# A change to a kernel

A Trainium2 kernel in raw Bass. Each change is traced through the code before it is run; then its result is given, and at the end why.

## The inputs

From the reference program:

~~~python
D_MODEL = 1024
BATCH = 1
SEQ = 512
DEPTH = 1
HEAD_DIM = 64
N_HEADS = 8
N_KV_HEADS = 2
GROUP = N_HEADS // N_KV_HEADS
WINDOW = 128
BLOCK = 128
ATTN_SCALE = HEAD_DIM ** -0.5
ATTN_WIDTH = N_HEADS * HEAD_DIM
KV_WIDTH = N_KV_HEADS * HEAD_DIM
CONV_GROUPS = 8
CONV_WIDTH = CONV_GROUPS * 64
CONV_K = 3
IN_WIDTH = ATTN_WIDTH + 2 * KV_WIDTH + 3 * CONV_WIDTH + 2 * D_MODEL
D_FF = 2816
FFN_CONV_K = 3
NORM_EPS = 1e-5
DEPTH_2 = 2
CHUNK = 64
MIX_WIDTH = D_MODEL
ATT_HEADS = 8
ATT_HEAD_DIM = 64
ATT_WIDTH = ATT_HEADS * ATT_HEAD_DIM
LEFT_CHUNKS = 8
BAND = (LEFT_CHUNKS + 1) * CHUNK
REL_CLIP = 256
RET_HEADS = 4
RET_HEAD_DIM = 128
RET_WIDTH = RET_HEADS * RET_HEAD_DIM
SPLIT_WIDTHS = (ATT_WIDTH, ATT_WIDTH, ATT_WIDTH, ATT_WIDTH,
                RET_WIDTH, RET_WIDTH, RET_WIDTH, RET_WIDTH)
IN_WIDTH_2 = sum(SPLIT_WIDTHS)
EPS = 1e-6
ROPE_BASE = 10000.0
NEG_INF = -1e30
_drawn_inputs = setup_inputs
def setup_inputs(seed=0):
    out = dict(first_inputs(seed))
    for name, value in second_inputs(seed + 1).items():
        if name != "x":
            out[name + "_2"] = value
    return out
def setup_inputs(seed=0):
    import zlib
    import numpy as np
    out = dict(_drawn_inputs(seed))
    spreads = {}
    factors = {'sinks': 7.599, 'ffn_norm': 2.922, 'rel_bias_2': 8.0, 'final_gain_2': 2.867}
    for name, (base, spread) in spreads.items():
        noise = np.random.default_rng([zlib.crc32(name.encode()), seed]).standard_normal(out[name].shape)
        drawn = base * np.exp(spread * noise) if base else spread * noise
        out[name] = __import__('jax').numpy.asarray(drawn.astype(out[name].dtype))
    for name, factor in factors.items():
        out[name] = (out[name] * factor).astype(out[name].dtype)
    return out
~~~

## The kernel

This version passes the check below. Parts that the changes do not touch are left out, as marked.

~~~python
from contextlib import ExitStack
import numpy as np
import concourse.bass as bass
from concourse import mybir
F32 = mybir.dt.float32
F32R = mybir.dt.float32r
I32 = mybir.dt.int32
ALU = mybir.AluOpType
ACT = mybir.ActivationFunctionType
P = 128
SEQ = 512
NB = SEQ // P
D = 1024
KT = D // P
D_FF = 2816
FT = D_FF // P
BAND = 639
MASKED = -1e30
NO_MAX = -3e38
EPS1, EPS2 = 1e-5, 1e-6
RET_HEADS, RET_DIM = 4, 128
FF_PASSES = FT // 2
IN1, BRANCH, OUT1, UP, DOWN = 0, 34, 42, 50, 94
IN2, OUT2, LAYER_UNITS = 116, 148, 40
UNITS = IN2 + 2 * LAYER_UNITS
LAYERS = 2
IN1_TILES = [0, 1, 2, 3, 4, 5, 6, 7, 10, 11, 14, 15, 8, 9, 12, 13, 16, 17] + list(range(18, 34))
VALUE_UNITS = 8
VALUE_COLUMNS = (1024, 3072)
IN2_PANELS = [256 * i for i in (0, 2, 1, 3, 8, 10, 9, 11, 6, 7, 14, 15)]
KEY_UNITS = (10, 11, 14, 15)
ROTATED_TILES = ("q0", "q1", "k0", "k1", "q2", "q3", "k2", "k3")
DOWN_ORDER = [0, 2, 1, 3, 4, 6, 5, 7]
# ... lines 34 to 46 stand in the diff
FIRST_UNITS = 4
def main_bank(u):
    if FIRST_UNITS <= u < FIRST_UNITS + 3:
        return u
    if ATT1 <= u < ATT1 + len(ROUNDS1) + 3:
        return (u - ATT1) % 3
    layer_unit = (u - IN2) % LAYER_UNITS
    if u >= IN2 and THREE_FIRST <= layer_unit < THREE_FIRST + THREE_UNITS:
        return (layer_unit - THREE_FIRST) % 3
    return u % 4
def last_use(u):
    return max((v for v in range(u) if main_bank(v) == main_bank(u)), default=None)
def emptied(u):
    return u + 1 if u < DOWN else u - IN2 + DOWN + 8 + 1
N_CONSTS = 2 + RET_HEADS * STATES
def shape_constants():
    c = np.arange(P)[None, :]
    p = np.arange(P)[:, None]
    table = np.zeros((P, RET_HEADS * SEQ + N_CONSTS), np.float32)
    for h in range(RET_HEADS):
        log_g = np.log1p(-(2.0 ** (-5.0 - h)))
        decay = np.exp(np.abs(c - p) * log_g) * RET_DIM ** -0.5
        decay[(p >= 64) & (c < 64)] = 0.0
        table[:, h * SEQ:h * SEQ + P] = decay
        table[:, h * SEQ + P:(h + 1) * SEQ] = np.exp((np.arange(P, SEQ) - MIDDLE) * log_g)
        keys = np.exp((MIDDLE - P * np.arange(STATES)[None, :] - p) * log_g) * RET_DIM ** -0.5
        table[:, RET_HEADS * SEQ + 2 + STATES * h:RET_HEADS * SEQ + 2 + STATES * (h + 1)] = keys
    inv = 1.0 / (np.float32(10000.0) ** np.linspace(0.0, 1.0, 64, dtype=np.float32))
    table[:, RET_HEADS * SEQ] = np.concatenate([inv, inv]).astype(np.float32)
    table[:, RET_HEADS * SEQ + 1] = np.where(np.arange(P) < 64, -1.0, 1.0)
    return table
def two_pi_parts(scale):
    rest, parts = 2 * np.pi * scale, []
    for _ in range(5):
        unit = 2.0 ** (np.floor(np.log2(rest)) - 8)
        part = np.floor(rest / unit) * unit
        parts.append(float(part))
        rest -= part
    return parts
def two_blocks_kernel(
    nc, x, mix_norm, w_in, b_in, sinks, conv_w, w_attn_branch, w_conv_branch, w_out, ffn_norm, w_up,
    ffn_conv_w, w_down, final_norm, positions_2, norm_gain_2, w_in_2, w_out_2, rel_bias_2,
    final_gain_2, out,
):
    constants = nc.inline_tensor(shape_constants(), name="shape_constants")
    constants = constants if isinstance(constants, bass.AP) else constants.ap()
    band_rows = nc.dram_tensor("band_rows", (16, BAND + 1), F32, kind="Internal").ap()
    base = (nc.sbuf_base + 63) // 64 * 64
    K = 1024
    placed = [base]
    def keep(name, shape, dt):
# ... lines 98 to 164 left out
    blocks_turned = at("blocks_turned", [P, 4, SEQ], F32, 80)
# ... lines 166 to 205 left out
    def turned1(n):
        return (both_sums, late_gates)[n % 2]
    def turned2(n):
        return (both_sums, before_decay, both_sums, rel_parts[0], rel_parts[1])[n]
    def part_at(n, half):
        return P * (2 * (n % 2) + half)
    def mixed_columns(n, step):
        return slice((2 * (n % 2) + step) * P, (2 * (n % 2) + step + 1) * P)
# ... lines 214 to 225 left out
    def spans(steps, blocks):
        at, placed = 0, []
        for t, b in steps:
            width = P * len(blocks(b))
            placed.append((t, b, blocks(b), slice(at, at + width)))
            at += width
        return placed
    rounds1 = [spans(steps, lambda b: list(range(max(b - 1, 0), b + 1))) for steps in ROUNDS1]
    rounds2 = [spans(steps, lambda b: list(range(b + 1))) for steps in ROUNDS2]
# ... lines 235 to 245 left out
    def sem(name):
        return nc.alloc_semaphore(name)
    piece_loaded = [[sem(f"piece_loaded{i}{j}") for j in range(2)] for i in range(2)]
    half_hi = sem("half_hi")
    half_lo = sem("half_lo")
    x_loaded = [sem(f"x_loaded{i}") for i in range(4)]
    mix_loaded = sem("mix_loaded")
    vec_loaded = sem("vec_loaded")
    raw_loaded = [sem("raw_loaded0"), sem("raw_loaded1")]
    bias_loaded = sem("bias_loaded")
    band_stored = sem("band_stored")
    rel_loaded = sem("rel_loaded")
    const_loaded = sem("const_loaded")
    out_stored = sem("out_stored")
    hi_ready = sem("hi_ready")
    lo_ready = sem("lo_ready")
    unit_done = sem("unit_done")
    bank_empty = sem("bank_empty")
    mean_ready = sem("mean_ready")
    ident_ready = sem("ident_ready")
    vec_turned = sem("vec_turned")
    cols_ready = sem("cols_ready")
    x_turned = sem("x_turned")
    h_ready = sem("h_ready")
    band_ready = sem("band_ready")
    x_hi_ready = sem("x_hi_ready")
    x_ready = sem("x_ready")
    sq_ready = sem("sq_ready")
    sq_added = sem("sq_added")
    final_added = sem("final_added")
    norm_summed = sem("norm_summed")
    norm_inverted = sem("norm_inverted")
    root_ready = sem("root_ready")
    diagonal_ready = sem("diagonal_ready")
    factor_spread = sem("factor_spread")
    factor_ready = sem("factor_ready")
    decay_loaded = sem("decay_loaded")
    pos_loaded = sem("pos_loaded")
    biased = sem("biased")
    v_turned = sem("v_turned")
    value_rows_done = sem("value_rows_done")
    v_ready = sem("v_ready")
    conv_made = sem("conv_made")
    conv_hi_ready = sem("conv_hi_ready")
    conv_ready = sem("conv_ready")
    scored = sem("scored")
    peaked = sem("peaked")
    peak_ready = sem("peak_ready")
    exp_ready = sem("exp_ready")
    probs_ready = sem("probs_ready")
    sinks_less = sem("sinks_less")
    sinks_exp = sem("sinks_exp")
# ... lines 298 to 303 stand in the diff
    attn_ready = sem("attn_ready")
    gate_ready = sem("gate_ready")
    merge_made = sem("merge_made")
    merged_hi_ready = sem("merged_hi_ready")
    merged_ready = sem("merged_ready")
    conv_started = sem("conv_started")
    up_made = sem("up_made")
    silu_ready = sem("silu_ready")
    g_made = sem("g_made")
    g_hi_ready = sem("g_hi_ready")
    g_ready = sem("g_ready")
    swap_ready = sem("swap_ready")
    straight_ready = sem("straight_ready")
    rotated = sem("rotated")
    ret_scored = sem("ret_scored")
    ret_decayed = sem("ret_decayed")
    ret_k_turned = sem("ret_k_turned")
    ret_k_ready = sem("ret_k_ready")
    ret_q_ready = sem("ret_q_ready")
    ret_state_made = sem("ret_state_made")
    ret_state_ready = sem("ret_state_ready")
    ret_mixed = sem("ret_mixed")
    ret_read = sem("ret_read")
    ret_squared = sem("ret_squared")
    ret_inverted = sem("ret_inverted")
    ret_root_ready = sem("ret_root_ready")
    ret_scaled = sem("ret_scaled")
    ret_turned = sem("ret_turned")
    ret_normed = sem("ret_normed")
    y_made = sem("y_made")
    y_hi_ready = sem("y_hi_ready")
    y_ready = sem("y_ready")
    angle_ready = sem("angle_ready")
    rotary_ready = sem("rotary_ready")
    masked = sem("masked")
    gain_loaded = sem("gain_loaded")
    h_turned = sem("h_turned")
    h_copied = sem("h_copied")
    rows_done = sem("rows_done")
    left_added = sem("left_added")
    left_gained = sem("left_gained")
    left_ready = sem("left_ready")
    right_added = sem("right_added")
    right_squared = sem("right_squared")
    right_ready = sem("right_ready")
    row_inverted = sem("row_inverted")
    row_root = sem("row_root")
    vector_step = sem("vector_step")
    scalar_step = sem("scalar_step")
    pool_step = sem("pool_step")
    class Steps:
        def __init__(self, engine, semaphore):
            self.engine, self.semaphore, self.n = engine, semaphore, 0
            self.counts = {}
        def then(self, instruction):
            self.n += 1
            instruction.then_inc(self.semaphore, 1)
        def settle(self):
            self.engine.wait_ge(self.semaphore, self.counts.get(self.n, self.n))
        def enter_pass(self, passes_before, per_pass):
            self.first = self.n
            self.counts = {self.n + j: self.engine.snap(passes_before * per_pass + (self.n + j))
                           for j in range(1, per_pass + 1)}
        def leave_loop(self, passes):
            self.n, self.counts = self.first + passes * (self.n - self.first), {}
    def snapped(engine, values):
        return [v if isinstance(v, int) else engine.snap(v) for v in values]
    def pass_taps(j, i):
        return taps[:].rearrange("p (j g i c) -> p j g i c", j=3, g=2, c=2)[:, j, :, bass.ds(i, 1), :]\
            .rearrange("p j g i c -> p j g (i c)")
    def tile_rows(w, k0, kn, c0, cn):
        return w[k0 * P:(k0 + kn) * P, c0:c0 + cn].rearrange("(k p) c -> p k c", p=P)
    ROWS = IN2 + LAYER_UNITS * (LAYERS - 1) + 32
    TURN_H = 3
# ... lines 378 to 384 stand in the diff
        if in_rows(u):
            return raw[:, u // 2 % 2, 4 * (u % 2):4 * (u % 2) + 4, :].rearrange("p r (a c) -> p (r a) c", a=2)
        return raw[:, u // 2 % 2, :, (u % 2) * P:(u % 2 + 1) * P]
    def weight_rows(u, k):
        return [w[:, u % 4, 4 * (k % 2):4 * (k % 2) + 4, :].rearrange("p r c -> p (r c)")
                for w in (w_hi, w_lo)]
    block_cm = nc.Block()
    block = block_cm.__enter__()
    @block.sync
    def _(sp):
        moves = [((ATT1_SLOTS[r] + 16) / 8, r, turned1(r // 2)) for r in range(0, len(ROUNDS1), 2)]
        for layer in range(LAYERS):
            moves += [(IN2 + LAYER_UNITS * layer + (ATT2_SLOTS[r] + 16) / 8,
                       len(ROUNDS1) + len(ROUNDS2) * layer + r, turned2(r // 2)) for r in range(0, len(ROUNDS2), 2)]
        def move_blocks(n, turned):
            sp.wait_ge(probs_turned, 2 * n + 4)
            if n >= 4:
# ... lines 402 to 409 stand in the diff
                move_blocks(r, turned)
        def panel(n, first, second):
            moves_before(n)
            if n >= 2:
                sp.wait_ge(lo_ready, 2 * n - 2)
            load(n % 2, first, second)
        def load(slot, first, second):
            sp.dma_start(raw[:, slot, 0:4, :], first).then_inc(raw_loaded[slot], 16)
            sp.dma_start(raw[:, slot, 4:8, :], second).then_inc(raw_loaded[slot], 16)
        def projection(n, w, c0):
            panel(n, tile_rows(w, 0, 4, c0, 256), tile_rows(w, 4, 4, c0, 256))
        def x_chunk(c):
            sp.dma_start(x_rows[:, :, 256 * c:256 * c + 256],
                         x[0, :, 256 * c:256 * c + 256].rearrange("(b p) d -> p b d", p=P))\
                .then_inc(x_loaded[c], 16)
        def small_loads():
            rows = lambda v: v.rearrange("(t p) -> t p", p=P)
            sp.dma_start(vec_rows[C_BIN:C_FFN, :], rows(b_in[0])).then_inc(vec_loaded, 16)
            sp.dma_start(vec_rows[C_FFN:C_FIN, :], rows(ffn_norm[0])).then_inc(vec_loaded, 16)
            sp.dma_start(vec_rows[C_FIN:C_GAIN, :], rows(final_norm)).then_inc(vec_loaded, 16)
            sp.dma_start(vec_rows[C_GAIN:C_FGAIN, :],
                          norm_gain_2.rearrange("l (t p) -> (l t) p", p=P)).then_inc(vec_loaded, 16)
            sp.dma_start(vec_rows[C_FGAIN:C_CONV, :], rows(final_gain_2)).then_inc(vec_loaded, 16)
            sp.dma_start(vec_rows[C_CONV:N_COLS, :],
                          conv_w[0].rearrange("j (t p) -> (j t) p", p=P)).then_inc(vec_loaded, 16)
            sp.dma_start(tap_rows[:], ffn_conv_w[0].rearrange("j (t c) -> (j t) c", c=P)
                          .rearrange("(a p) c -> p a c", a=2)).then_inc(vec_loaded, 16)
            sp.dma_start(sink_cols[:], sinks.to_broadcast((P, 8))).then_inc(vec_loaded, 16)
            sp.dma_start(bias_rows[:], rel_bias_2.rearrange("l h r -> (l h) r")).then_inc(bias_loaded, 16)
            sp.dma_start(consts[:], constants[:, RET_HEADS * SEQ:])\
                .then_inc(const_loaded, 16)
        FIRST_PIECES = ((0, 2), (2, 2), (4, 4))
        def first_panel(i, piece):
            k, n = FIRST_PIECES[piece]
            rows = tile_rows(w_in[0], k, n, IN1_TILES[2 * i] * P, 256)
            sp.dma_start(raw[:, i, k:k + n, :], rows)\
                .then_inc(piece_loaded[i][piece] if piece < 2 else raw_loaded[i], 16)
        x_chunk(0)
        first_panel(0, 0)
        first_panel(1, 0)
        x_chunk(1)
        first_panel(0, 1)
        first_panel(1, 1)
        x_chunk(2)
        first_panel(0, 2)
        first_panel(1, 2)
        x_chunk(3)
        small_loads()
        for i in range(2, 17):
            projection(i, w_in[0], IN1_TILES[2 * i] * P)
            if i == 6:
                sp.wait_ge(band_ready, 1)
                sp.dma_start(band_rows, band[:]).then_inc(band_stored, 16)
# ... lines 463 to 467 left out
        with sp.Fori(0, FF_PASSES) as i:
            counts = snapped(sp, [4 * i + UP - 2, 4 * i + UP])
            columns = snapped(sp, [256 * i, 256 * i + D_FF])
            for part in range(2):
                halves = [w_up[0][512 * j:512 * j + 512, bass.ds(columns[part], 256)]
                          .rearrange("(k p) c -> p k c", p=P) for j in range(2)]
                sp.wait_ge(lo_ready, counts[part])
                load((UP // 2 + part) % 2, *halves)
        for i in range(11):
            pair = []
            for j in (2 * i, 2 * i + 1):
                half, k = j // 11, 2 * (j % 11)
                rows = tile_rows(w_down[0], k, 2, 512 * half, 512)
                pair.append(rows.rearrange("p k (c n) -> p k c n", c=2))
            n = DOWN // 2 + i
            sp.wait_ge(lo_ready, 2 * n - 2)
            for j in range(2):
                dst = raw[:, n % 2, 4 * j:4 * j + 4, :].rearrange("p (k c) n -> p k (c n)", c=2)
                src = pair[j].rearrange("p k c n -> p k (c n)")
                sp.dma_start(dst, src).then_inc(raw_loaded[n % 2], 16)
        def rows_panel(n, w, pair, column):
            moves_before(n)
            sp.wait_ge(lo_ready, 2 * n - 2)
            for e in range(2):
                sp.dma_start(raw[:, n % 2, 4 * e:4 * e + 4, :].rearrange("p (k r) c -> p k (r c)", k=2),
                             tile_rows(w, 2 * (pair + e), 2, column, 512)).then_inc(raw_loaded[n % 2], 16)
        for layer in range(LAYERS):
# ... lines 495 to 504 left out
        sp.wait_ge(rotated, 8 * LAYERS)
        sp.dma_start(gain_row[:], final_gain_2.rearrange("(a d) -> a d", a=1).to_broadcast((P, D)))\
            .then_inc(gain_loaded, 16)
        for b in range(NB):
            rows = slice(b * P, (b + 1) * P)
            sp.wait_ge(right_ready, b + 1)
            sp.dma_start(out[0, rows, 512:], out_rows[:, b, 512:]).then_inc(out_stored, 16)
            sp.wait_ge(left_ready, b + 1)
            sp.dma_start(out[0, rows, 0:512], out_rows[:, b, 0:512]).then_inc(out_stored, 16)
        sp.wait_ge(out_stored, 32 * NB)
    @block.tensor
    def _(pe):
        def products(u, bank, rows, right_hi, right_lo, first, last, waits=None):
            for j, r in enumerate(rows):
                if waits:
                    waits(j)
                hi, lo = w_hi[:, u % 4, r, :], w_lo[:, u % 4, r, :]
                pe.matmul(bank, hi, right_hi[j], start=first and j == 0, stop=False)
                pe.matmul(bank, hi, right_lo[j], start=False, stop=False)
                done = pe.matmul(bank, lo, right_hi[j], start=False, stop=last and j == len(rows) - 1)
            return done
        def operands_wait(u):
            pe.wait_ge(lo_ready, u + 1)
            if last_use(u) is not None:
                pe.wait_ge(bank_empty, emptied(last_use(u)))
        def project(u, phase, between=None, hi=x_hi, lo=x_lo, ready=x_ready, wait=False):
            operands_wait(u)
            bank = all_banks[main_bank(u)][:]
            for k in range(KT):
                if wait:
                    pe.wait_ge(ready, KT * phase + k + 1)
                done = products(u, bank, [k], [hi[:, k, :]], [lo[:, k, :]], k == 0, k == KT - 1)
                if k == KT - 1:
                    done.then_inc(unit_done, 1)
                if between:
                    between(k + 1)
        def sum_tokens(column, *squared):
            for b in range(NB):
                for j, tile in enumerate(squared):
                    done = pe.matmul(aux[3][:, column + b:column + b + 1], tile[:, b * P:(b + 1) * P],
                                     mean[:, 0:1], start=j == 0, stop=j == len(squared) - 1)
            return done
        def sum_norm(count, norms=1):
            pe.wait_ge(sq_added, count)
            if norms == 2:
                pe.wait_ge(final_added, KT)
            for which in range(norms):
                done = sum_tokens(NB * which, sum_sq[:, which, :])
            done.then_inc(norm_summed, 1)
        def spread_diagonal():
            pe.matmul(aux[3][:], ones[:], diag_hi[:].rearrange("p b s -> p (b s)"),
                      start=True, stop=False)
            return pe.matmul(aux[3][:], ones[:], diag_lo[:].rearrange("p b s -> p (b s)"),
                             start=False, stop=True)
        def spread_factor(index):
            pe.wait_ge(diagonal_ready, index + 1)
            if index == 3:
                pe.wait_ge(factor_ready, 3)
            spread_diagonal().then_inc(factor_spread, 1)
        def turn_v():
            for b in range(NB):
                done = pe.transpose(aux[3][:, b * P:(b + 1) * P], v_raw[:, b * P:(b + 1) * P], ident[:])
# ... lines 567 to 572 stand in the diff
                for j, kb in enumerate(blocks):
                    for half in range(2):
                        rows = slice(64 * half, 64 * half + 64)
                        at = part_at(n, half) + columns.start // 4 + 32 * j
                        done = pe.matmul(aux[3][rows, mixed_columns(n, step)], value(t, kb, half),
                                         turned[:, :, at:at + 32],
                                         start=j == 0, stop=j == len(blocks) - 1)
            done.then_inc(mixed, 1)
        def score(n, spans, queries, keys):
            for t, b, blocks, columns in spans:
                query = queries[:, t, b * P:(b + 1) * P]
                key = keys(t)[:, blocks[0] * P:(blocks[-1] + 1) * P]
                for half in range(2):
                    if n >= 2 and columns.start == 0:
                        pe.wait_ge(peaked, 2 * (n - 2) + half + 1)
                    rows = slice(64 * half, 64 * half + 64)
                    done = pe.matmul(round_banks(n)[half][:, columns], query[rows], key[rows], start=True, stop=True)
                    if columns == spans[-1][3]:
                        done.then_inc(scored, 1)
        def attention_slot(r, first, rounds, queries, keys, value, turned):
            for m in rounds_scored(r, rounds):
                score(first + m, rounds[m], queries, keys)
            for m in rounds_mixed(r, rounds):
                mix(first + m, rounds[m], value, turned(m // 2))
        pe.wait_ge(mean_ready, 1)
        def warm_up(times):
            for _ in range(times):
                pe.transpose(main[3][:, 0:P], ident[:], ident[:])
        for _ in range(5):
            pe.matmul(main[3][:, 0:P], mean[:], mean[:], start=True, stop=True)
        pe.wait_ge(ident_ready, 1)
        pe.wait_ge(mix_loaded, 16)
        pe.transpose(aux[3][:, 0:KT], vec_rows[0:KT, :], ident[0:KT, 0:KT]).then_inc(vec_turned, 1)
        warm_up(5)
        def turn_x(k):
            pe.wait_ge(x_loaded[k // 2], 16)
            if k == 3:
                pe.wait_ge(cols_ready, 1)
            if k >= 4:
                pe.wait_ge(h_ready, k - 3)
            for b in range(NB):
                done = pe.transpose(aux[k % 4][:, b * P:(b + 1) * P], x_rows[:, b, k * P:(k + 1) * P],
                                    ident[:])
            done.then_inc(x_turned, 1)
        def first_step(u):
            hi, lo = w_hi[:, u % 4, 0, :], w_lo[:, u % 4, 0, :]
            pe.wait_ge(x_hi_ready, 1)
            pe.wait_ge(half_hi, u + 1)
            pe.matmul(main[u][:], hi, x_hi[:, 0, :], start=True, stop=False)
            yield
# ... lines 623 to 658 left out
        def slot1(r):
            if r == 0:
                pe.wait_ge(v_ready, 1)
                pe.wait_ge(bank_empty, emptied(ATT1 - 1))
            attention_slot(r, 0, rounds1, q1, lambda t: k_twice[:, t // 2, :],
                           lambda t, kb, half: v_rows[:, kb, t // 2, :], turned1)
        sum_norm(KT)
        pe.wait_ge(cols_ready, 2)
        for u in range(IN1 + FIRST_UNITS, BRANCH):
            def between(k, u=u):
                if k == 4 and u == 5:
                    spread_factor(0)
                if 8 * u + k in ATT1_SLOTS:
                    slot1(ATT1_SLOTS.index(8 * u + k))
# ... lines 673 to 676 left out
        for u in range(BRANCH, OUT1):
            operands_wait(u)
            if u == BRANCH:
                pe.wait_ge(attn_ready, 4)
                pe.wait_ge(conv_ready, 4)
                pe.wait_ge(mixed_read, len(ROUNDS1))
# ... lines 683 to 724 left out
        for layer in range(LAYERS):
            u0 = IN2 + LAYER_UNITS * layer
            def slot2(r, layer=layer, u0=u0):
                if r == 0 and layer == LAYERS - 1:
                    pe.wait_ge(h_copied, KT)
                for t in range(4):
                    if t in [step[0] for m in rounds_scored(r, ROUNDS2) for step in ROUNDS2[m]]:
                        pe.wait_ge(bank_empty, emptied(u0 + KEY_UNITS[t]))
                attention_slot(r, len(ROUNDS1) + len(ROUNDS2) * layer, rounds2, q2, lambda t: k2[:, t, :],
                               lambda t, kb, half: v2[:, kb, t * P + 64 * half:t * P + 64 * half + 64],
                               turned2)
            def ret_score(head, n):
                pe.wait_ge(rotated, 8 * layer + ROTATED_TILES.index(f"k{head}") + 1)
# ... lines 738 to 879 left out
    def _(act):
# ... lines 881 to 898 left out
        def square(n, k, two=False):
# ... lines 900 to 915 left out
        def exps(n, r, spans, soft, sinks=False):
            for half in range(2):
                act.wait_ge(peak_ready, 2 * n + half + 1)
                for step, (t, b, blocks, columns) in enumerate(spans):
                    which = (slice(None), n % 2, half, slice(step, step + 1))
# ... lines 921 to 924 left out
            if sinks:
                act.wait_ge(sinks_less, n + 1)
                which = (slice(None), n % 2, slice(None), slice(0, len(spans)))
# ... lines 928 to 938 left out
        def split_piece(u, piece):
            act.wait_ge(raw_loaded[u // 2] if piece == 2 else piece_loaded[u // 2][piece], 16)
            rows = (slice(0, 2), slice(2, 4), slice(4, 8))[piece]
            act.activation(w_hi[:, u, rows, :], raw[:, u // 2, rows, (u % 2) * P:(u % 2 + 1) * P],
# ... lines 943 to 979 left out
        for u in range(IN1, BRANCH):
            tile = IN1_TILES[u]
            for r, steps_before in enumerate(ATT1_SLOTS):
                if 8 * u < steps_before <= 8 * u + 8:
                    slot1(r)
            for r in range(0, len(ROUNDS1), 2):
                if 8 * u < ATT1_SLOTS[r] + DIVIDED_AFTER <= 8 * u + 8:
# ... lines 987 to 1017 left out
            for t in range(4):
                if 8 * u < ATT1_SLOTS[2 * t + 4] <= 8 * u + 8:
# ... lines 1020 to 1054 left out
        def feed_forward(i, first):
# ... lines 1056 to 1058 left out
            before, now, after = snapped(act, [2 * i - 1, 2 * i, 2 * i + 1])
# ... lines 1060 to 1062 left out
            steps.then(act.activation(last_taps[:], pass_taps(slice(2, 3), i), ACT.Copy))
            for part in range(4):
# ... lines 1065 to 1070 left out
                if not first:
                    act.wait_ge(g_made if part < 2 else g_ready, (before, now)[part % 2])
# ... lines 1073 to 1078 left out
                if part == 0 and not first:
                    finish_value(1, before, now)
# ... lines 1081 to 1112 left out
        for layer in range(LAYERS):
            u0 = IN2 + LAYER_UNITS * layer
            def slot2(r, layer=layer):
                attention_slot(r, len(ROUNDS1) + len(ROUNDS2) * layer, rounds2, soft2, False)
                if r == 6:
                    act.wait_ge(mixed, len(ROUNDS1) + len(ROUNDS2) * layer + 4)
# ... lines 1119 to 1140 left out
            def slot(s, layer=layer):
# ... lines 1142 to 1144 left out
                for r in range(0, len(ROUNDS2), 2):
                    if 4 * s < ATT2_SLOTS[r] + DIVIDED_AFTER <= 4 * s + 4:
                        for m in (r, r + 1):
                            normalise(len(ROUNDS1) + len(ROUNDS2) * layer + m, rounds2[m], soft2_pair[m % 2])
# ... lines 1149 to 1155 left out
            for i in range(32):
# ... lines 1157 to 1167 left out
                if 17 <= i < 25:
                    n = 8 * layer + i - 17
                    act.wait_ge(bank_empty, emptied(u - 1))
                    if n >= 2:
                        act.wait_ge(rotated, n - 1)
# ... lines 1173 to 1236 left out
    def _(dve):
# ... lines 1238 to 1251 left out
        def invert_norm(index, eps, two=False):
# ... lines 1253 to 1259 left out
            norms = slice(0, 2 if two else 1)
# ... lines 1261 to 1263 left out
                steps.then(dve.tensor_scalar(diag_hi[:, b, :], ident[:], r_tok[:, which, b:b + 1], None,
                                             ALU.mult))
            steps.settle()
            for b in range(NB):
                done = dve.scalar_tensor_tensor(diag_lo[:, b, :], ident[:], r_tok[:, which, b:b + 1],
                                                diag_hi[:, b, :].bitcast(F32), ALU.mult, ALU.subtract)
            done.then_inc(ready, 1)
        def apply_factor(u, target, scale=None):
            if scale is None:
                dve.tensor_tensor(target, all_banks[main_bank(u)][:], factor[:], ALU.mult).then_inc(bank_empty, 1)
            else:
                dve.scalar_tensor_tensor(target, all_banks[main_bank(u)][:], scale, factor[:], ALU.mult, ALU.mult)\
                    .then_inc(bank_empty, 1)
        def soften(n, r, spans, table, scale, start, soft):
            for half in range(2):
                dve.wait_ge(scored, 2 * n + half + 1)
                if n >= 2:
                    dve.wait_ge(probs_turned, 2 * (n - 2) + half + 1)
                for step, (t, b, blocks, columns) in enumerate(spans):
                    done = dve.tensor_tensor_reduce(
                        soft(r, half)[:, columns], round_banks(n)[half][:, columns], table(t, b, half), scale,
                        start(t, half), ALU.add, ALU.max, peak[:, n % 2, half, step:step + 1])
                done.then_inc(peaked, 1)
            for half in range(2):
                dve.wait_ge(peaked, 2 * n + half + 1)
                steps_of = slice(0, len(spans))
                dve.tensor_scalar(neg_peak[:, n % 2, half, steps_of], peak[:, n % 2, half, steps_of],
                                  -1.0, None, ALU.mult).then_inc(peak_ready, 1)
        def read_mixed(n, target):
            dve.wait_ge(mixed, n - n % 2 + 2)
            columns = slice(mixed_columns(n, 0).start, mixed_columns(n, target.shape[1] - 1).stop)
            mixed_rows = aux[3][:, columns].rearrange("p (e s) -> p e s", s=P)
            dve.tensor_copy(target, mixed_rows).then_inc(mixed_read, 1)
        def subtract_from_sinks(n, spans):
            t, steps_of = spans[0][0], len(spans)
            for half in range(2):
                dve.wait_ge(peak_ready, 2 * n + half + 1)
            sinks_of = sink_cols[:, 2 * t:2 * t + 2].rearrange("p (h o) -> p h o", o=1)
            dve.tensor_tensor(sink_exp[:, n % 2, :, 0:steps_of], neg_peak[:, n % 2, :, 0:steps_of],
                              sinks_of.to_broadcast((P, 2, steps_of)), ALU.add).then_inc(sinks_less, 1)
        def find_shares(n, spans, with_sink):
            for half in range(2):
                dve.wait_ge(exp_ready, 2 * n + half + 1)
            which = (slice(None), n % 2, slice(None), slice(0, len(spans)))
            if with_sink:
                dve.wait_ge(sinks_exp, n + 1)
                steps.then(dve.tensor_tensor(total[which], total[which], sink_exp[which], ALU.add))
                steps.settle()
            dve.reciprocal(share[which], total[which]).then_inc(shares_ready, 1)
        def turn(n, r, spans, soft):
# ... lines 1314 to 1319 stand in the diff
                                      [:, :, :, width // 4:], 0.0))
                steps.settle()
            for half in range(2):
                dve.wait_ge(probs_ready, 2 * n + half + 1)
                places = blocks_turned[:, :, part_at(n, half):part_at(n, half) + width // 4]
                dve.transpose(places.rearrange("p b (k i) -> p k b i", i=32),
                              soft(r, half)[:, 0:width].rearrange("p (k b j) -> p k b j", b=4, j=32))\
                    .then_inc(probs_turned, 1)
        dve.wait_ge(vec_turned, 1)
        dve.tensor_copy(cols[:, C_MIX:C_MIX + KT], aux[3][:, 0:KT]).then_inc(cols_ready, 1)
        def split_piece(u, piece):
            dve.wait_ge(hi_ready if piece == 2 else half_hi, u + 1 + FIRST_UNITS * (piece == 1))
            rows = (slice(0, 2), slice(2, 4), slice(4, 8))[piece]
            dve.tensor_tensor(w_lo[:, u, rows, :], raw[:, u // 2, rows, (u % 2) * P:(u % 2 + 1) * P],
                              w_hi[:, u, rows, :].bitcast(F32), ALU.subtract)\
                .then_inc(lo_ready if piece == 2 else half_lo, 1)
        def rest_x(k):
            dve.wait_ge(x_hi_ready, k + 1)
            dve.scalar_tensor_tensor(x_lo[:, k, :], aux[k % 4][:], cols[:, C_MIX + k:C_MIX + k + 1],
                                     x_hi[:, k, :].bitcast(F32), ALU.mult, ALU.subtract)\
                .then_inc(x_ready, 1)
        def keep_x(k):
            dve.tensor_copy(h[:, k, :], aux[k % 4][:]).then_inc(h_ready, 1)
        dve.wait_ge(cols_ready, 1)
        rest_x(0)
        for u in range(FIRST_UNITS):
            split_piece(u, 0)
        rest_x(1)
        for u in range(FIRST_UNITS):
            split_piece(u, 1)
        keep_x(0)
        rest_x(2)
        keep_x(1)
        for k in range(3, KT):
            rest_x(k)
            keep_x(k - 1)
            if k in (3, 4):
                split_piece(2 * k - 6, 2)
                split_piece(2 * k - 5, 2)
        keep_x(KT - 1)
        dve.wait_ge(vec_turned, 2)
        steps.then(dve.tensor_copy(cols[:, KT:], aux[0][:, KT:N_COLS]))
        steps.then(dve.tensor_copy(taps[:], aux[0][:, 128:260]))
        steps.settle()
        dve.tensor_tensor(gg[:], cols[:, C_FIN:C_FIN + KT], cols[:, C_GAIN:C_GAIN + KT], ALU.mult)\
            .then_inc(cols_ready, 1)
        split(4)
        split(5)
        invert_norm(0, EPS1)
        dve.wait_ge(root_ready, 1)
# ... lines 1370 to 1376 left out
        def slot1(r):
# ... lines 1378 to 1381 left out
            for m in rounds_mixed(r, rounds1):
                read_mixed(m, mixed_tile(q1, ROUNDS1[m]))
# ... lines 1384 to 1412 left out
        for u in range(IN1, BRANCH):
            for r, steps_before in enumerate(ATT1_SLOTS):
                if 8 * u < steps_before <= 8 * u + 8:
                    slot1(r)
            for r in range(0, len(ROUNDS1), 2):
                if 8 * u < ATT1_SLOTS[r] + SHARES_AFTER <= 8 * u + 8:
# ... lines 1419 to 1425 left out
            if 8 * u + 8 in ATT1_SLOTS:
                for m in rounds_turned(ATT1_SLOTS.index(8 * u + 8), rounds1):
# ... lines 1428 to 1434 left out
            for t in range(4):
                if 8 * u < ATT1_SLOTS[2 * t + 4] <= 8 * u + 8:
# ... lines 1437 to 1495 left out
        def feed_forward(i, first):
            units = snapped(dve, [4 * i + UP + j for j in range(9)])
            tiles = snapped(dve, [4 * i + j for j in range(-1, 4)])
            two_before, before, now, after = snapped(dve, [2 * i + j for j in range(-2, 2)])
            if not first:
                steps.enter_pass(i - 1, 5)
            for part in range(4):
# ... lines 1503 to 1515 left out
                if part == 0:
                    if not first:
                        dve.wait_ge(up_made, tiles[1])
                    steps.then(dve.tensor_copy(early_taps[:], pass_taps(slice(0, 2), i)))
                    steps.settle()
                if part < 2 and not first:
                    gated_rest(2 + part, (two_before, before)[part], (before, now)[part])
# ... lines 1523 to 1595 left out
        for layer in range(LAYERS):
            u0 = IN2 + LAYER_UNITS * layer
            def slot2(r, layer=layer):
                first = len(ROUNDS1) + len(ROUNDS2) * layer
# ... lines 1600 to 1605 left out
                for m in rounds_mixed(r, rounds2):
                    read_mixed(first + m, mixed_tile(q2, ROUNDS2[m]))
# ... lines 1608 to 1638 left out
            def slot(s):
# ... lines 1640 to 1642 left out
                for r in range(0, len(ROUNDS2), 2):
                    if 4 * s < ATT2_SLOTS[r] + SHARES_AFTER <= 4 * s + 4:
                        for m in (r, r + 1):
                            find_shares(len(ROUNDS1) + len(ROUNDS2) * layer + m, rounds2[m], False)
# ... lines 1647 to 1665 left out
            for i in range(32):
# ... lines 1667 to 1688 left out
                elif i < 24:
# ... lines 1690 to 1692 left out
                    if n >= 2:
                        dve.wait_ge(rotated, n - 1)
# ... lines 1695 to 1699 left out
                if 8 * i + 8 in ATT2_SLOTS:
                    for m in rounds_turned(ATT2_SLOTS.index(8 * i + 8), rounds2):
                        turn(len(ROUNDS1) + len(ROUNDS2) * layer + m, m, rounds2[m], soft2)
# ... lines 1703 to 1741 left out
            return dve.tensor_tensor(h_rows(half, b), bank, h_rows(half, b), ALU.add)
        def wide(row):
            return row.rearrange("p (k c) -> p k c", c=P)
        for v in range(4):
            dve.wait_ge(unit_done, ROWS + v + 1)
            split(ROWS + v + 4)
        dve.wait_ge(h_copied, KT)
        dve.wait_ge(gain_loaded, 16)
        for b in range(NB):
            add_rows(0, b).then_inc(left_added, 1)
            dve.wait_ge(left_added, b + 1)
            dve.tensor_tensor(wide(out_rows[:, b, 0:512]), h_rows(0, b), wide(gain_row[:, 0:512]), ALU.mult)\
                .then_inc(left_gained, 1)
        for b in range(NB):
            dve.wait_ge(rows_done, b + 1)
            add_rows(1, b).then_inc(right_added, 1)
            dve.wait_ge(right_squared, b + 1)
            steps.then(dve.scalar_tensor_tensor(r_tok[:, 0, b:b + 1], row_sums[:, 0, b:b + 1], EPS2,
                                                row_sums[:, 1, b:b + 1], ALU.add, ALU.add))
            steps.settle()
            dve.reciprocal(r_tok[:, 0, b:b + 1], r_tok[:, 0, b:b + 1]).then_inc(row_inverted, 1)
            dve.wait_ge(row_root, b + 1)
            dve.scalar_tensor_tensor(wide(out_rows[:, b, 512:]), h_rows(1, b), r_tok[:, 0, b:b + 1],
                                     wide(gain_row[:, 512:]), ALU.mult, ALU.mult).then_inc(right_ready, 1)
    @block.gpsimd
    def _(pool):
        steps = Steps(pool, pool_step)
        pool.memset(mean[:], 1.0 / D).then_inc(mean_ready, 1)
        steps.then(pool.memset(ident[:], 0.0))
        steps.then(pool.memset(ones[:].bitcast(F32), 1.0))
        steps.then(pool.memset(window[:], 0.0))
        steps.settle()
        pool.affine_select(out=ident[:], in_=ident[:], compare_op=ALU.not_equal, fill=1.0, base=0,
                           pattern=[[-1, P]], channel_multiplier=1).then_inc(ident_ready, 1)
        steps.then(pool.affine_select(out=window[:], in_=window[:], compare_op=ALU.is_gt, fill=MASKED,
                                      base=0, pattern=[[1, 256]], channel_multiplier=-1))
        steps.settle()
        steps.then(pool.affine_select(out=window[:], in_=window[:], compare_op=ALU.is_ge, fill=MASKED,
                                      base=P, pattern=[[-1, 256]], channel_multiplier=1))
        steps.settle()
        pool.memset(conv_in[:, 0:2], 0.0).then_inc(ident_ready, 1)
        def gather(n0, norms_read):
            for k in range(KT):
                tile = squares[:, k % 2, :]
                pool.wait_ge(sq_ready, n0 + k + 1)
                if k == 0:
                    if norms_read:
                        pool.wait_ge(norm_summed, norms_read)
                    pool.tensor_copy(sum_sq[:, 0, :], tile).then_inc(sq_added, 1)
                else:
# ... lines 1792 to 1798 stand in the diff
        pool.memset(up_in[:, :, 0:2], 0.0).then_inc(ident_ready, 1)
        gather(2 * KT, 2)
        for layer in range(LAYERS):
# ... lines 1802 to 1807 stand in the diff
                steps.then(pool.tensor_tensor(swapped(n), swapped(n), sin_t[:], ALU.mult))
                steps.settle()
                pool.wait_ge(straight_ready, n + 1)
                kind, head = ROTATED_TILES[n % 8]
                if n % 8 == 4:
                    pool.wait_ge(probs_turned, 2 * (len(ROUNDS1) + len(ROUNDS2) * (layer + 1)))
                target = (rq if kind == "q" else rk)[:, int(head), :]
                pool.tensor_tensor(target, straight(n), swapped(n), ALU.add).then_inc(rotated, 1)
            if layer < LAYERS - 1:
                gather((3 + layer) * KT, 3 + layer)
    block_cm.__exit__(None, None, None)
_INS = ["x", "mix_norm", "w_in", "b_in", "sinks", "conv_w", "w_attn_branch", "w_conv_branch", "w_out",
        "ffn_norm", "w_up", "ffn_conv_w", "w_down", "final_norm", "positions_2", "norm_gain_2",
        "w_in_2", "w_out_2", "rel_bias_2", "final_gain_2"]
_OUT = ((1, 512, 1024), "float32")
def kernel(**inputs):
    import numpy as _np
    import concourse.bacc as _bacc
    from concourse import mybir as _mybir
    from concourse.bass_utils import run_bass_kernel_spmd as _run
    nc = _bacc.Bacc("TRN2", target_bir_lowering=False, num_devices=1)
    arrays, args = {}, []
    for name in _INS:
        a = _np.ascontiguousarray(inputs[name])
        arrays[f"in_{name}_dram"] = a
        args.append(nc.dram_tensor(f"in_{name}_dram", a.shape, _mybir.dt.from_np(a.dtype),
                                   kind="ExternalInput").ap())
    shape, dtype = _OUT
    args.append(nc.dram_tensor("out_dram", shape, _mybir.dt.from_np(_np.dtype(dtype)),
                               kind="ExternalOutput").ap())
    two_blocks_kernel(nc, *args)
    r = _run(nc, [arrays], core_ids=[0])
    return r.results[0]["out_dram"]
~~~

## The check

Each version is built for the chip and then run in the instruction-level simulator with its race detector on. The run must end, and the outputs must be finite and agree with the reference within bounds. A version can fail by a data race, a semaphore race, a deadlock, NaN or inf, wrong values, a read of memory that it has not written, or a refusal by the build. The simulator fills memory that was never written with NaN and refuses most reads of bytes that still belong to an earlier tile.

## Change 1, to the kernel above

~~~diff
--- before.py
+++ after.py
@@ -34,13 +34,13 @@
 ROUNDS1 = [[(t, 2 * j), (t, 2 * j + 1)] for t in range(4) for j in range(2)]
 ROUNDS2 = [steps for t in (0, 2) for steps in
            ([(t, 0), (t, 2)], [(t, 3)], [(t + 1, 0), (t + 1, 2)], [(t, 1), (t + 1, 1)], [(t + 1, 3)])]
-ATT1_SLOTS = [156 + 16 * (r // 2) + 12 * (r % 2) for r in range(len(ROUNDS1) + 3)]
+ATT1_SLOTS = [164 + 16 * (r // 2) + 12 * (r % 2) for r in range(len(ROUNDS1) + 3)]
 ATT2_SLOTS = [92 + 16 * (r // 2) + 12 * (r % 2) for r in range(len(ROUNDS2) + 3)]
 SHARES_AFTER = 4
 DIVIDED_AFTER = 8
 STATES = NB - 1
 MIDDLE = SEQ // 2
-ATT1 = 19
+ATT1 = 20
 C_MIX, C_BIN, C_FFN, C_FIN, C_GAIN, C_FGAIN, C_CONV = 0, 8, 42, 50, 58, 74, 82
 N_COLS = 94
 THREE_FIRST, THREE_UNITS = 8, 15
@@ -298,6 +298,7 @@
     shares_ready = sem("shares_ready")
     probs_turned = sem("probs_turned")
     turned_ready = [sem(f"turned_ready{i}") for i in range(2)]
+    corners_ready = sem("corners_ready")
     mixed = sem("mixed")
     mixed_read = sem("mixed_read")
     attn_hi_ready = sem("attn_hi_ready")
@@ -378,7 +379,7 @@
     def h_rows(half, b):
         return h[:, 4 * half:4 * half + 4, b * P:(b + 1) * P]
     def turned_count(n):
-        return 256 * (n // 4 + 1)
+        return 192 * (n // 4 + 1)
     def in_rows(u):
         return u >= ROWS or u >= IN2 and (u - IN2) % LAYER_UNITS < VALUE_UNITS
     def raw_unit(u):
@@ -402,8 +403,9 @@
                 sp.wait_ge(mixed, n - 2)
             for a in range(4):
                 for b in range(4):
-                    sp.dma_start(turned[32 * b:32 * b + 32, a, :], blocks_turned[32 * a:32 * a + 32, b, :])\
-                        .then_inc(turned_ready[n // 2 % 2], 16)
+                    if a != b:
+                        sp.dma_start(turned[32 * b:32 * b + 32, a, :], blocks_turned[32 * a:32 * a + 32, b, :])\
+                            .then_inc(turned_ready[n // 2 % 2], 16)
         def moves_before(n):
             while moves and moves[0][0] < 2 * n - 6:
                 unit, r, turned = moves.pop(0)
@@ -567,6 +569,7 @@
             done.then_inc(v_turned, 1)
         def mix(n, spans, value, turned):
             pe.wait_ge(turned_ready[n // 2 % 2], turned_count(n))
+            pe.wait_ge(corners_ready, n // 2 + 1)
             if n >= 2:
                 pe.wait_ge(mixed_read, n - n % 2)
             for step, (t, b, blocks, columns) in enumerate(spans):
@@ -1314,6 +1317,7 @@
             if n >= 2:
                 before = n - n % 2 - 2
                 dve.wait_ge(turned_ready[before // 2 % 2], turned_count(before))
+                dve.wait_ge(corners_ready, before // 2 + 1)
             width = spans[-1][3].stop
             if n == 0:
                 steps.then(dve.memset(blocks_turned[:, :, 0:2 * P].rearrange("p b (h c) -> p b h c", h=2)
@@ -1792,7 +1796,18 @@
                     pool.wait_ge(sq_added, n0 + k)
                     pool.tensor_tensor(sum_sq[:, 0, :], sum_sq[:, 0, :], tile, ALU.add)\
                         .then_inc(sq_added, 1)
+        def keep_corners(n, turned):
+            pool.wait_ge(probs_turned, 2 * n + 4)
+            if n >= 4:
+                pool.wait_ge(mixed, n - 2)
+            for a in range(4):
+                rows = slice(32 * a, 32 * a + 32)
+                done = pool.tensor_copy(turned[rows, a, :], blocks_turned[rows, a, :])
+            done.then_inc(corners_ready, 1)
+            pool.wait_ge(corners_ready, n // 2 + 1)
         gather(0, 0)
+        for r in range(0, len(ROUNDS1), 2):
+            keep_corners(r, turned1(r // 2))
         gather(KT, 1)
         pool.wait_ge(merged_ready, KT)
         pool.wait_ge(unit_done, UP)
@@ -1802,6 +1817,10 @@
             pool.wait_ge(rel_loaded, 16 * (layer + 1))
             pool.memset(rel[0:64, :, 0:64], MASKED).then_inc(masked, 1)
             for n in range(8 * layer, 8 * layer + 8):
+                if n % 8 in (2, 4):
+                    pool.wait_ge(rotated, n)
+                for r in {0: (0, 2, 4), 2: (6,), 4: (8,)}.get(n % 8, ()):
+                    keep_corners(len(ROUNDS1) + len(ROUNDS2) * layer + r, turned2(r // 2))
                 pool.wait_ge(swap_ready, n + 1)
                 if n == 0:
                     pool.wait_ge(rotary_ready, 2)
~~~

### Trace

1. The hunks in order.
 - Constants: `ATT1_SLOTS` base 156→164 and `ATT1` 19→20. This moves `main_bank`, the `moves` times and slot 1 on every engine.
 - New semaphore `corners_ready`.
 - `turned_count`: 256→192 per use.
 - `move_blocks`: only `a != b` DMAs from `blocks_turned` to `turned`.
 - `mix`: PE also waits `corners_ready >= n // 2 + 1`.
 - `turn`: DVE also waits `corners_ready >= before // 2 + 1`.
 - Pool: new `keep_corners`, four `tensor_copy` of 32 partitions x 512 columns, called for rounds 0, 2, 4, 6 of attention 1.
 - Pool, second part: calls at n%8 = 0 (r = 0, 2, 4), 2 (r = 6), 4 (r = 8), with `wait_ge(rotated, n)` before the last two.

2. DMA counts. 4x4 minus 4 diagonal = 12 DMAs, 12*16 = 192. The index is `n // 2 % 2`. Pairs n = 0, 4 give 192, 384 on semaphore 0; n = 2, 6 the same on semaphore 1. Layer 0 starts at n = 8 (pair 4, 8//4+1 = 3). Layer 1 starts at n = 18: pair 9, parity 1, after pairs 1, 3, 5, 7; 18//4+1 = 5. The count matches. `move_blocks` for pair n+4 waits `mixed >= n+2`, and PE mixed pair n only after its full 192, so increments of two uses cannot mix.

3. Are the copied bytes right? The omitted DMA had a = b: `turned[32a:32a+32, a, :] <- blocks_turned[32a:32a+32, a, :]`. `keep_corners` writes exactly that. Sixteen blocks are covered once each. The SP-queue DMA cannot cast, so both tiles share a dtype, and `blocks_turned` is F32; a Pool copy in fp32 keeps the values. Both are in SBUF, starts are 0, 32, 64, 96. Legal.

4. Is every source byte written? The copy reads all 512 columns. Round 0 is (0,0),(0,1): width 128+256 = 384, so 96 columns per half; the n == 0 memset fills columns 96 to 127 of both halves and settles. Round 1 is 512 wide, 128 columns per half. All four parts are written before `probs_turned` reaches 4, which is the wait `2 * 0 + 4`. Later narrower rounds leave old finite values.

5. Only the last of the four copies increments. Does that cover the first three? They touch different Q7 cores. The Trainium skill's GPSIMD engine reference warns that consecutive Pool instructions are no barrier between cores, yet completion needs all eight cores, idle ones answering too, and its tensor engine page calls GPSIMD per-Q7 strict FIFO. A core cannot answer the fourth copy before its share of the earlier ones. No copy reads another's output. The following `wait_ge(corners_ready, n // 2 + 1)` holds Pool; calls come in order of n, one increment per pair: n = 0→1, 6→4, 8→5, 16→9, 18→10.

6. WAR on `blocks_turned`: `turn(n)` with n = 2 has before = 0 and waits 192 plus corners 1; n = 3 the same. n = 18 has before = 16 and waits corners 9. WAR on `turned`: pair 4 overwrites `both_sums` of pair 0; `pool.wait_ge(mixed, 2)` means rounds 0 and 1 are mixed. For n = 10 (`before_decay`) the wait is mixed 8. `both_sums` at n = 12 waits mixed 10, so rounds 8 and 9 are read. `rel_parts[0]` at n = 14 waits `probs_turned` 32, the same condition SP has. PE reads after both waits.

7. Does Pool lack an order that SP's `lo_ready` waits gave? The earlier owners of `both_sums` and `late_gates` are mostly in omitted lines. `probs_turned` comes after DVE's own program up to there and the act and PE steps it needed. The printed act line `act.wait_ge(mixed, ... + 4)` at r == 6 orders reuse after PE, which waited for corners. No printed line opens a gap.

8. Bank shift. Slots are 164, 176, 180, 192, ..., 244. 164 = 8*20+4, so slot 0 is inside unit 20. Units 20 to 30 use (u-20)%3. Unit 19 uses 19%4 = 3, and slot 0 waits `emptied(19)` = 20 before bank 3 is used for scores. Unit 20→0 (last use 16), 21→1 (17), 22→2 (18), 23→0 (20). Unit 31→3 has last use 19; could scores still be read there? Slot index 10 is step 244, unit 30 k = 4; the mix of rounds 6 and 7, which needs `probs_turned` 16, is there by the length of the slot list, so softening has ended. Unit 32→0 waits for 29, unit 33→1 for 30, unit 34→2 for 28.

9. `late_gates` holds turned pairs 2 and 6, and the last mix moves from step 236 to 244. Could a gate overwrite it? The writing lines are omitted. A gate of unit 30 can be written only after `unit_done` 31, whose matmul follows the k = 4 mix on PE, where matmuls complete in order. The four-tile shape agrees with units 30 to 33. This is the narrowest place of the shift, not shown to fail.

10. SP move times for attention 1: 22.5, 24.5, 26.5, 28.5 against 2n-6. They go before panels 15, 16, 17, 18. Panel 17 waits `lo_ready` 32; unit 31 is split about four units ahead, before the mix at 30.5. The branch panels are in omitted lines; the move needs one that calls `moves_before`. Turns at 8u+8 = 176, 192, 208, 224 are u = 21, 23, 25, 27. No cycle.

11. Pool order in attention 1: `gather(0, 0)` ends with the first norm, needed before any scaled query. `gather(KT, 1)` serves the norm after out1, later than mixing. Neither blocks the other.

12. Rotations in a layer: can Pool stall? ATT2 slots are 92, 104, 108, 120, 124, 136, 140, 152, .... DVE turns sit at i = 12, 14, 16, 18, 20. r = 4 is turned at i = 16, before the first swap of act at i = 17. r = 6 at n = 2 needs rotated 2 (swap from i = 18), turns at i = 18, and mixed 12, the mix of r = 2 at step 140, whose corners came at n = 0. Act at i = 20 (n = 3) waits rotated 2, not 4. r = 8 at n = 4 needs rotated 4, `probs_turned` 36 (i = 20) and mixed 14 near step 156. DVE's turn of r = 8 waits corners of r = 6 and needs at most rotated 3 first; Pool n = 2 gives that once r = 6 is copied. PE's mix of r = 8 is near step 188. The existing n%8 == 4 wait is 2*(8+10) = 36 for layer 0, the same 36. Acyclic.

13. Layer 1: `keep_corners(18)` comes after `gather(24, 3)` and `rel_loaded` 32. The reload of `rel` over pairs 14 and 16 is in omitted act lines; PE's `mixed` already follows corners. The memset of `rel` precedes the softening that reads it, so placing copies after it adds no loop.

14. Weighing: bytes, counts, waits in both directions and progress all close on printed lines. The riskiest new access is Pool's write into `turned`, closed by `pool.wait_ge(mixed, n - 2)` and PE's `corners_ready` wait. What remains is the one-unit shift against omitted lines, `late_gates` above all. The forecast is a pass.

Verdict before the run: it passes the check (chance of passing: 80 in 100).

### Result

The version passed the check.

## Why change 1 passed

A near version failed with a data race:

~~~text
RaceCondition: Serialization hazard (Pool instruction with Q7 core 0 reading SBUF partitions 32-47 then Pool instruction with Q7 core 2 reading SBUF partitions 32-47): the earlier instruction is Pool instruction #65 and engine Pool is only synchronized with Pool instructions through #63 when the current instruction issues; two Q7 cores both reading, or both writing, the same 16 SBUF partitions at the same time can corrupt data and hang the Pool engine (seen on trn2 hardware). Make the Pool engine wait for the earlier instruction's completion before it issues the current one.
Earlier instruction:
[cut]
~~~

From that version to this one:

~~~diff
--- before.py
+++ after.py
@@ -1805,4 +1805,5 @@
                 done = pool.tensor_copy(turned[rows, a, :], blocks_turned[rows, a, :])
             done.then_inc(corners_ready, 1)
+            pool.wait_ge(corners_ready, n // 2 + 1)
         gather(0, 0)
         for r in range(0, len(ROUNDS1), 2):
@@ -1817,4 +1818,6 @@
             pool.memset(rel[0:64, :, 0:64], MASKED).then_inc(masked, 1)
             for n in range(8 * layer, 8 * layer + 8):
+                if n % 8 in (2, 4):
+                    pool.wait_ge(rotated, n)
                 for r in {0: (0, 2, 4), 2: (6,), 4: (8,)}.get(n % 8, ()):
                     keep_corners(len(ROUNDS1) + len(ROUNDS2) * layer + r, turned2(r // 2))
~~~

A Pool compute instruction counts its Q7 cores from the operand's start partition (the message's core numbers fit this). All four corner copies therefore run on cores 0 and 1; the copy with `a` = 1 reads partitions 32-47 with core 0. A 128-partition Pool operation reads those partitions with core 2. The rule that decides the case comes from the message: two cores both reading, or both writing, the same 16 partitions need a completion wait between them. The GPSIMD page adds that consecutive Pool instructions are no barrier between cores.

The near version lacked `pool.wait_ge(corners_ready, n // 2 + 1)`. Its message shows core 0, then core 2, on 32-47. The likely pair is a copy and the following `swapped(n)` multiply, since no printed line makes `swap_ready` wait for the corner copies just issued; the lines that raise it are left out. The added wait puts all four copies before any later Pool instruction.

`pool.wait_ge(rotated, n)` closes the reverse order: the previous full-width add finishes before copies start at 32, 64 and 96. That order without the wait: not run. The four copies need no waits among themselves, because each covers its own 32 partitions. Before round 0 of attention 1, `probs_turned` likely implies the first gather finished, through the norm; some links are left out.

On a chip. No chip run of this version is shown, and a pass in the simulator leaves that open.

The trace in hindsight. The forecast was right, but the trace never raised the hazard that decides the case. Step 5 came nearest: it noted that the new wait "holds Pool", but used it for count order only. False step: 5, "They touch different Q7 cores"; all four copies use cores 0 and 1, counted from 0, 32, 64 and 96. Step 12 treated the `rotated` waits only as a stall risk, never as the protection against two cores on the same partitions. The counts of 192, the corner totals 1, 4, 5, 9, 10 and slots 164 to 244 recount correctly. Steps 7, 9, 10, 12 and 13 rested partly on left-out lines. The pass settles, for the simulator, the doubts on `late_gates` and progress.

To carry over. When Pool instructions on 32-partition slices stand beside full-width ones, count the Q7 cores from each operand's start partition and check for a completion wait in both orders.
